# A change to a kernel

A Trainium2 kernel in raw Bass. Each change is traced through the code before it is run; then its result is given, and at the end why.

## The inputs

From the reference program:

~~~python
D_MODEL = 2048
BATCH = 1
SEQ = 256
DEPTH = 1
CHUNK = 64
EPS = 1e-6
NEG_INF = -1e30
D_MIX = D_MODEL
SSD_HEADS = 16
SSD_HEAD_DIM = (D_MIX // 2) // SSD_HEADS
D_SSD = SSD_HEADS * SSD_HEAD_DIM
SSD_GROUPS = 2
D_STATE = 128
CONV_WIDTH = 4
CONV_DIM = D_SSD + 2 * SSD_GROUPS * D_STATE
ATT_HEADS = 16
ATT_KV_HEADS = 2
ATT_HEAD_DIM = (D_MIX - D_SSD) // ATT_HEADS
D_ATT = ATT_HEADS * ATT_HEAD_DIM
D_KV = ATT_KV_HEADS * ATT_HEAD_DIM
WINDOW = 128
WINDOW_CHUNKS = WINDOW // CHUNK
IN_SPLITS = (D_SSD, D_SSD + CONV_DIM, D_SSD + CONV_DIM + SSD_HEADS,
             D_SSD + CONV_DIM + SSD_HEADS + D_ATT,
             D_SSD + CONV_DIM + SSD_HEADS + D_ATT + D_KV)
IN_PROJ_DIM = D_SSD + CONV_DIM + SSD_HEADS + D_ATT + 2 * D_KV
PEER_HEADS = 8
PEER_N_KEYS = 128
PEER_N_EXPERTS = PEER_N_KEYS * PEER_N_KEYS
PEER_QUERY_DIM = 256
PEER_HALF = PEER_QUERY_DIM // 2
PEER_TOPK = 16
PEER_TOKEN_BLOCK = 128
kernel_name = "hybrid_ssd_swa_sink_peer_block"
def setup_inputs(seed: int = 0) -> dict:
    key = jax.random.key(seed)
    ks = jax.random.split(key, 18)
    f32 = jnp.float32
    nl = DEPTH
    def nrm(k, shape, scale):
        return jax.random.normal(k, shape, f32) * scale
    def gain(k, shape):
        return 1.0 + 0.02 * jax.random.normal(k, shape, f32)
    dt0 = jnp.exp(jax.random.uniform(ks[5], (nl, SSD_HEADS), f32, math.log(1e-3), math.log(1e-1)))
    return {
        "x": nrm(ks[0], (BATCH, SEQ, D_MODEL), 1.0),
        "norm1_g": gain(ks[1], (nl, D_MODEL)),
        "w_in": nrm(ks[2], (nl, D_MODEL, IN_PROJ_DIM), D_MODEL ** -0.5),
        "conv_w": nrm(ks[3], (nl, CONV_WIDTH, CONV_DIM), CONV_WIDTH ** -0.5),
        "conv_b": nrm(ks[4], (nl, CONV_DIM), 0.02),
        "dt_bias": dt0 + jnp.log(-jnp.expm1(-dt0)),
        "a_log": jnp.log(jax.random.uniform(ks[6], (nl, SSD_HEADS), f32, 1.0, 16.0)),
        "d_skip": gain(ks[7], (nl, SSD_HEADS)),
        "ssd_norm_g": gain(ks[8], (nl, D_SSD)),
        "attn_sinks": nrm(ks[9], (nl, ATT_HEADS), 0.5),
        "attn_norm_g": gain(ks[10], (nl, D_ATT)),
        "w_out": nrm(ks[11], (nl, D_MIX, D_MODEL), D_MIX ** -0.5),
        "norm2_g": gain(ks[12], (nl, D_MODEL)),
        "peer_wq": nrm(ks[13], (nl, D_MODEL, PEER_HEADS * PEER_QUERY_DIM), D_MODEL ** -0.5),
        "peer_keys": nrm(ks[14], (nl, PEER_HEADS, 2, PEER_N_KEYS, PEER_HALF), PEER_HALF ** -0.5),
        "peer_u": nrm(ks[15], (nl, PEER_N_EXPERTS, D_MODEL), D_MODEL ** -0.5),
        "peer_v": nrm(ks[16], (nl, PEER_N_EXPERTS, D_MODEL), PEER_HEADS ** -0.5),
        "norm_f_g": gain(ks[17], (D_MODEL,)),
    }
def setup_inputs(seed=0):
    import zlib
    import numpy as np
    out = dict(_drawn_inputs(seed))
    spreads = {}
    factors = {'conv_b': 2.71,
     'd_skip': 18.557,
     'ssd_norm_g': 12.06,
     'attn_sinks': 8.0,
     'attn_norm_g': 11.344,
     'norm2_g': 10.62,
     'norm_f_g': 7.97}
    for name, (base, spread) in spreads.items():
        noise = np.random.default_rng([zlib.crc32(name.encode()), seed]).standard_normal(out[name].shape)
        drawn = base * np.exp(spread * noise) if base else spread * noise
        out[name] = __import__('jax').numpy.asarray(drawn.astype(out[name].dtype))
    for name, factor in factors.items():
        out[name] = (out[name] * factor).astype(out[name].dtype)
    return out
~~~

## The kernel

This version passes the check below. Parts that the changes do not touch are left out, as marked.

~~~python
from contextlib import ExitStack
import concourse.bass as bass
from concourse import mybir
F32 = mybir.dt.float32
F32R = mybir.dt.float32r
U32 = mybir.dt.uint32
ALU = mybir.AluOpType
ACT = mybir.ActivationFunctionType
AX = mybir.AxisListType.X
ds = bass.ds
P = 128
T = 256
D = 2048
KT = D // P
TB = T // P
SSD_HEADS, HEAD_DIM, GROUPS = 16, 64, 2
D_SSD = SSD_HEADS * HEAD_DIM
SSD_TILES = D_SSD // P
CONV_W = 4
CONV_TILES = SSD_TILES + 2 * GROUPS
PEER_HEADS, TOPK, N_KEYS = 8, 16, 128
EPS = 1e-6
LOWEST = -3.0e38
BLK = T + P
# ... lines 25 to 30 stand in the diff
C_V_TAB = C_U + N_KEYS
C_END = C_V_TAB + N_KEYS
# ... lines 33 to 37 left out
BATCH_CHUNKS = ROUTE_SPAN * BATCH_STEPS
BATCH = BATCH_STEPS * TOPK
ZERO_CHUNKS = 4
PIECE = 1024
H_PARTS = 4
RING = 4
X_T, H_T, Y_T, SQ, XN = (k * KT * T for k in range(5))
_small = {}
# ... lines 46 to 49 left out
    _small[_name] = (_at, _n)
    _at += _n
SMALL = _at
class Order:
    def __init__(self, eng, sem):
        self.eng, self.sem, self.n, self.here = eng, sem, 0, 0
    def step(self, ins):
        ins.then_inc(self.sem, 1)
        self.n = self.n + 1
        self.here += 1
    def settle(self):
        self.eng.wait_ge(self.sem, self.n)
    def enter(self, i, per):
        self.base, self.per, self.here = self.n, per, 0
        self.n = self.base + i * per
    def leave(self, rounds):
        assert self.here == self.per, (self.here, self.per)
# ... lines 67 to 72 stand in the diff
        def sb(stack, name, cols, dt=F32):
            return stack.enter_context(nc.sbuf_tensor(name, [P, cols], dt))
        def sem(name):
            return ctx.enter_context(nc.semaphore(name))
        raw = sb(ctx, "raw", RING * PIECE)
        high = sb(ctx, "high", RING * PIECE, F32R)
# ... lines 79 to 83 left out
        big = sb(ctx, "big", N_KEYS * T)
        side = sb(ctx, "side", 1536)
        consts = sb(ctx, "consts", 2 * P)
        ident, iota = consts[:, 0:P], consts[:, P:2 * P]
        with ExitStack() as early:
            act_hi = sb(early, "act_hi", KT * T, F32R)
            act_lo = sb(early, "act_lo", KT * T, F32R)
# ... lines 91 to 97 left out
        ps = ctx.enter_context(nc.psum_tensor("ps", [P, 8, 512], F32))
        def view(at, cols):
            return big[:, at:at + cols]
        x_sb, h_sb, y_sb, sq_sb, xn_sb = (view(a, KT * T) for a in (X_T, H_T, Y_T, SQ, XN))
        UP = CONV_W - 1 + T + 1
        CONV_IN, XBC = 20480, 20480 + CONV_TILES * UP
        QZ = XBC + CONV_TILES * T
        conv_in = view(CONV_IN, CONV_TILES * UP).rearrange("p (c u) -> p c u", u=UP)
        X_TOK = H_T
        x_tok = view(X_TOK, TB * D_SSD)
        E_AT = H_T + TB * D_SSD
        expo = [view(E_AT + k * BLK, BLK) for k in range(2)]
        m_sb = [view(E_AT + (2 + k) * BLK, BLK) for k in range(2)]
        xdt = [view(E_AT + 4 * BLK + k * P, P) for k in range(2)]
        TAIL = QZ + KT * T
        cb_m = [view(TAIL + g * BLK, BLK) for g in range(GROUPS)]
        k_t = view(TAIL + 2 * BLK, T)
        v_t = view(TAIL + 2 * BLK + T, T)
# ... lines 116 to 127 stand in the diff
        A3 = A2 + 4 * BLK
        prob_t = [view(A3 + k * 2 * BLK, 2 * BLK).rearrange("p (e m) -> p e m", e=2) for k in range(2)]
# ... lines 130 to 132 left out
        SCORES = QZ
# ... lines 134 to 151 left out
        rs_v, rs_r = (view(XBC + (2 + 3 * k) * T, 3 * T) for k in range(2))
        h_sq = [view(XBC + (8 + k) * T, T) for k in range(2)]
        h_sum = view(XBC + 10 * T, T)
        rstd1 = view(TAIL + 2 * BLK + 3 * T + 4 * SSD_HEADS, T)
        def sm(name, lo=0, n=None):
            at, size = _small[name]
            return side[:, at + lo:at + lo + (size if n is None else n)]
        zeros = side[:, SMALL:SMALL + T]
# ... lines 160 to 165 stand in the diff
        keys_in = sem("keys_in")
        raw_in = [sem(f"raw_in{k}") for k in range(RING)]
        hi_done = sem("hi_done")
        lo_done = sem("lo_done")
        used = sem("used")
        taken = sem("taken")
        squared = sem("squared")
# ... lines 173 to 178 stand in the diff
        tile_ok = sem("tile_ok")
        tile_hi = sem("tile_hi")
# ... lines 181 to 183 left out
        x_summed = sem("x_summed")
        dve_own = sem("dve_own")
        pads_ok = sem("pads_ok")
        conv_ok = sem("conv_ok")
        silu_ok = sem("silu_ok")
# ... lines 189 to 201 stand in the diff
        y_ok = sem("y_ok")
        y_out = sem("y_out")
# ... lines 204 to 230 left out
        last_sq = sem("last_sq")
        last_var = sem("last_var")
# ... lines 233 to 238 stand in the diff
        @block.sync
        def _(sp):
            def load(c, par, src):
                for half in range(2):
                    s = 2 * par + half
                    if not (isinstance(c, int) and c < 2):
                        sp.wait_ge(lo_done, 2 * c + half - 3)
                    sp.dma_start(slot(raw, s), src[:, half * PIECE:(half + 1) * PIECE]).then_inc(raw_in[s], 16)
            def load_all(tab, first, count, extra=None):
                with sp.Fori(0, count // 2) as i:
                    for j in range(2):
                        load(first + 2 * i + j, (first + j) % 2, tab[2 * i + j])
                        if extra:
# ... lines 252 to 268 stand in the diff
                dst = gate_scratch[ds(ZERO_CHUNKS * group, ZERO_CHUNKS)].rearrange("r c t -> c r t")
                src = zeros.rearrange("p (o t) -> p o t", o=1).broadcast_to([P, ZERO_CHUNKS, T])
                sp.dma_start(dst, src).then_inc(cleared, 16)
            sp.wait_ge(zeros_ok, 1)
            load_all(w_out, C_OUT, KT, lambda e, par: clear(e))
            load_all(w_q, C_WQ, 2 * PEER_HEADS, lambda e, par: clear(KT + e))
            sp.wait_ge(taken, C_WQ)
            sp.dma_start(h_scratch, h_sb).then_inc(h_saved, 16)
# ... lines 277 to 293 left out
            for q in range(H_PARTS + 2):
# ... lines 295 to 298 left out
                else:
                    a, b = (q - H_PARTS) * D // 2, (q - H_PARTS + 1) * D // 2
                    sp.dma_start(g_last[:, a:b], g_f[:, a:b]).then_inc(gf_in, 16)
            second_table(H_PARTS + 2, N_KEYS // 2 - 1)
            for tb in range(TB):
                for q in range(2):
                    sp.wait_ge(last_ok, 2 * tb + q + 1)
                    n = D // 2
                    sp.dma_start(out[tb * P:(tb + 1) * P, q * n:(q + 1) * n],
                                 big[:, (2 * tb + q) * n:(2 * tb + q + 1) * n]).then_inc(stored, 16)
# ... lines 309 to 330 stand in the diff
                pool.wait_ge(picks_ok, r // BATCH_STEPS + 1)
                if h:
                    pool.wait_ge(scattered[(h - 1) * TB + tb], 16 * TOPK)
                for at in range(r * TOPK, (r + 1) * TOPK):
                    nc.gpsimd.indirect_dma_start(
                        out=gate_cells, out_offset=bass.IndirectOffsetOnAxis(ap=cells_sb[:, at:at + 1], axis=0),
# ... lines 337 to 392 stand in the diff
                nc.scalar.activation(q_in[j], big[:, ds(QZ + s * T, T)], ACT.Copy,
                                     scale=float(HEAD_DIM) ** -0.5).then_inc(q_ok, 1)
            def take_pt(s, j):
                act.wait_ge(pt_ok, s + 1)
                nc.scalar.activation(prob_t[j], ps[:, 4:6, 0:BLK], ACT.Copy).then_inc(pt_out, 1)
# ... lines 398 to 442 left out
            act.wait_ge(o_out, SSD_TILES)
            square_y(2)
            square_y(3)
            act.wait_ge(mix_ok, 2)
# ... lines 447 to 453 stand in the diff
                cut_high(C_OUT + m + 1, (C_OUT + j + 1) % 2)
# ... lines 455 to 458 left out
                nc.scalar.activation(h_sq[j], h_sb[:, ds(m * T, T)], ACT.Square).then_inc(h_squared, 1)
# ... lines 460 to 525 left out
        def _(dve):
            own = Order(dve, dve_own)
            V = nc.vector
            def cut_low_piece(c, par, half):
                s = 2 * par + half
                dve.wait_ge(hi_done, 2 * c + half + 1)
                V.tensor_tensor(slot(low, s), slot(raw, s), slot(high, s).bitcast(F32),
                                ALU.subtract).then_inc(lo_done, 1)
            def cut_low(c, par):
                for half in range(2):
                    cut_low_piece(c, par, half)
            def newton(v, r):
                t = v
                own.step(V.reciprocal(r, r))
                own.settle()
                own.step(V.scalar_tensor_tensor(out=t, in0=r, scalar=-0.5, in1=v, op0=ALU.mult, op1=ALU.mult))
                own.settle()
                own.step(V.tensor_tensor(t, t, r, ALU.mult))
                own.settle()
                own.step(V.scalar_tensor_tensor(out=r, in0=t, scalar=1.5, in1=r, op0=ALU.add, op1=ALU.mult))
                own.settle()
            def inverse_root(k, v, r, sums):
                dve.wait_ge(summed, k + 1)
                for bank, n, at, width in sums:
                    ins = V.tensor_scalar(v[:, at:at + n], ps[:, bank, 0:n], 1.0 / width, EPS, ALU.mult, ALU.add)
# ... lines 551 to 560 stand in the diff
                    for kk in range(4 * q, 4 * q + 4):
                        ins = scale_tile(kk)
# ... lines 563 to 667 stand in the diff
                V.tensor_tensor(m_sb[p], expo[p], big[:, ds(TAIL + (s // steps) * BLK, BLK)], ALU.mult)
                for b in range(TB):
# ... lines 670 to 672 left out
                ins.then_inc(m_ok, 1)
# ... lines 674 to 680 left out
            def ssd_step(s, j, first=False):
                c = C_Q + s + 1
                for p in range(2):
                    seg(2 * s + p, p)
                cut_low_piece(c, (C_Q + j + 1) % 2, 0)
                weigh(2 * s, 0, s)
                weigh(2 * s + 1, 1, s)
                cut_low_piece(c, (C_Q + j + 1) % 2, 1)
# ... lines 689 to 695 stand in the diff
                for j in range(2):
                    ssd_step(2 * i + j, j)
# ... lines 698 to 746 left out
            half = SSD_TILES // GROUPS
            def scale_y(kk):
                a, b, n = kk * T, (kk + 1) * T, min(kk // half, 2)
# ... lines 750 to 756 stand in the diff
                V.tensor_tensor(lo[:, ds(m * T, T)], y_sb[:, ds(m * T, T)], hi[:, ds(m * T, T)].bitcast(F32),
                                ALU.subtract).then_inc(tile_lo, 1)
# ... lines 759 to 942 left out
            for tb in range(TB):
# ... lines 944 to 948 left out
                for q in range(2):
                    n = D // 2
                    V.scalar_tensor_tensor(
# ... lines 952 to 954 left out
                        op0=ALU.mult, op1=ALU.mult).then_inc(last_ok, 1)
        @block.tensor
# ... lines 957 to 965 stand in the diff
                    pe.wait_ge(lo_done, 2 * c + half + 1)
                    if ready:
# ... lines 968 to 973 stand in the diff
                        mm(acc, wh, a_hi, start=(kk == 0), stop=False)
                        mm(acc, wh, a_lo, start=False, stop=False)
                        ins = mm(acc, wl, a_hi, start=False, stop=(kk == KT - 1))
                    ins.then_inc(used, 1)
                    if midway and half == 0:
                        midway()
            def sum_tiles(bank, lo, tiles, src, start=True, stop=True):
                for n, t in enumerate(tiles):
# ... lines 982 to 1027 stand in the diff
                    pe.wait_ge(y_out, h - 1)
                dst = ps[p * HEAD_DIM:(p + 1) * HEAD_DIM, 4 + p, 0:T]
                mm(dst, xdt[p][:, 0:HEAD_DIM], m_sb[p][:, 0:T], start=True, stop=True)
                mm(dst[:, P:T], xdt[p][:, HEAD_DIM:P], m_sb[p][:, T:BLK], start=False, stop=True,
                   skip_group_check=True).then_inc(y_ok, 1)
            def ssd_step(s, j, first=False):
# ... lines 1034 to 1044 stand in the diff
            for p in range(2):
                y_of(SSD_HEADS - 2 + p, p)
            pe.wait_ge(y_out, SSD_HEADS)
            def logits(s, j):
                pe.wait_ge(q_ok, s + 1)
                for e in range(2):
                    rows = slice(e * HEAD_DIM, (e + 1) * HEAD_DIM)
                    q, kk = q_in[j][rows], k_t[rows]
# ... lines 1053 to 1091 left out
            half = SSD_TILES // GROUPS
            pe.wait_ge(squared, 5)
            sum_tiles(7, 0, range(half), sq_sb).then_inc(summed, 1)
            pe.wait_ge(squared, 6)
            sum_tiles(2, 0, range(2 * half, 3 * half), sq_sb, stop=False)
            pe.wait_ge(squared, 7)
            sum_tiles(2, 0, range(3 * half, KT), sq_sb, start=False)
            pe.wait_ge(squared, 8)
            sum_tiles(3, 0, range(half, 2 * half), sq_sb).then_inc(summed, 1)
            product(C_OUT, C_OUT % 2, ready=(xl_ok, 6, 8))
            product(C_OUT + 1, (C_OUT + 1) % 2)
            with pe.Fori(1, KT // 2) as i:
                for j in range(2):
                    product(C_OUT + 2 * i + j, (C_OUT + j) % 2)
            query = dict(ins_hi=act2_hi, ins_lo=act2_lo)
            product(C_WQ, C_WQ % 2, ready=(tile_lo, KT // 2, KT), **query)
            pe.wait_ge(h_summed, 1)
            sum_tiles(7, 0, [0], h_sum).then_inc(summed, 1)
# ... lines 1110 to 1206 left out
    tri = np.concatenate([causal, np.ones((P, P), f32), causal], axis=1)
# ... lines 1208 to 1236 left out
        args.append(nc.dram_tensor(name, arrays[name].shape, F32, kind="ExternalInput").ap())
# ... lines 1238 to 1241 left out
~~~

## The check

Each version is built for the chip and then run in the instruction-level simulator with its race detector on. The run must end, and the outputs must be finite and agree with the reference within bounds. A version can fail by a data race, a semaphore race, a deadlock, NaN or inf, wrong values, a read of memory that it has not written, or a refusal by the build. The simulator fills memory that was never written with NaN and refuses most reads of bytes that still belong to an earlier tile. The race detector takes semaphore waits and drains, with what follows from them, as order. Queue order serves between TensorE's matmuls and transposes, except in the row-tile case below; on another engine it does not order a compute instruction's write after an earlier compute instruction's read, whatever the distance. It also counts as data races, when nothing orders them, two engines on one PSUM bank and 32-partition quadrant, reads included; two matmuls from different row tiles of one tiling mode into one bank and quadrant; and two Pool instructions in which different Q7 cores both read or both write the same 16 partitions, the cores being counted from each operand's start partition. A wait on an engine's compute instruction covers its earlier compute instructions. Most reads of SBUF or PSUM bytes last written under another tensor's name are refused, padding included.

## Change 1, to the kernel above

~~~diff
--- before.py
+++ after.py
@@ -25,6 +25,7 @@
 N_IN = 1 + CONV_TILES + 2 + 2 * SSD_TILES
 C_DT, C_CONV, C_K, C_V, C_Q = 0, 1, 1 + CONV_TILES, 2 + CONV_TILES, 3 + CONV_TILES
 C_Z = C_Q + SSD_TILES
+BC_TILES = 2 * GROUPS
 C_OUT = N_IN
 C_WQ = C_OUT + KT
 C_U = C_WQ + 2 * PEER_HEADS
@@ -67,6 +68,7 @@
         self.n = self.base + rounds * self.per
 def build(nc, x_t, small, id_iota, w_in, w_out, w_q, keys, u_tab, v_tab, g_f, out):
     h_scratch = nc.dram_tensor("h_scratch", (P, KT * T), F32).ap()
+    cs_scratch = nc.dram_tensor("cs_scratch", (1, SSD_HEADS * BLK), F32).ap()
     gate_scratch = nc.dram_tensor("gate_scratch", (N_KEYS, P, T), F32).ap()
     gate_cells = gate_scratch.rearrange("r c (t o) -> (r c t) o", o=1)
     with ExitStack() as ctx:
@@ -116,12 +118,15 @@
         v_tok = view(TAIL + 2 * BLK + 2 * T, TB * P)
         tok_t = view(TAIL + 2 * BLK + 3 * T, 4 * SSD_HEADS)
         assert TAIL + 2 * BLK + 4 * T + 4 * SSD_HEADS <= N_KEYS * T
-        cs_rows = view(SQ, SSD_HEADS * BLK)
+        cs_all = view(SQ, SSD_HEADS * BLK)
         DT = SQ + SSD_HEADS * BLK
-        dtv = [big[0:SSD_HEADS, DT + k * T:DT + (k + 1) * T] for k in range(6)]
-        cs = big[0:SSD_HEADS, DT + 6 * T:DT + 6 * T + BLK]
-        decay = big[0:SSD_HEADS, DT + 6 * T + BLK:DT + 6 * T + BLK + 1]
-        assert 6 * T + BLK + 1 <= 2048
+        dt_row = big[0:SSD_HEADS, DT:DT + T]
+        cs = big[0:SSD_HEADS, DT + T:DT + T + BLK]
+        decay = big[0:SSD_HEADS, DT + T + BLK:DT + T + BLK + 1]
+        DT_COLS = TB * SSD_HEADS
+        dtv = [view(DT + 2 * T + BLK + k * DT_COLS, DT_COLS) for k in range(5)]
+        dt_t = tok_t[:, 2 * SSD_HEADS:4 * SSD_HEADS]
+        assert 2 * T + BLK + 5 * DT_COLS <= 2048
         q_in = [view(SQ + k * T, T) for k in range(2)]
         A2 = SQ + 2 * T
         prob = [view(A2 + k * 2 * BLK, 2 * BLK).rearrange("p (e m) -> p e m", e=2) for k in range(2)]
@@ -160,6 +165,7 @@
         assert SMALL + T <= 6 * T
         gate_in = [side[:, (2 + k) * T:(3 + k) * T] for k in range(2)]
         w_full = [side[:, (4 + k) * T:(5 + k) * T] for k in range(2)]
+        gain_in = sem("gain_in")
         small_in = sem("small_in")
         consts_in = sem("consts_in")
         x_in = [sem(f"x_in{k}") for k in range(4)]
@@ -173,6 +179,8 @@
         summed = sem("summed")
         var_ok = sem("var_ok")
         root_ok = sem("root_ok")
+        x_hi = sem("x_hi")
+        x_lo = sem("x_lo")
         xn_ok = sem("xn_ok")
         xh_ok = sem("xh_ok")
         xl_ok = sem("xl_ok")
@@ -189,13 +197,20 @@
         dt_neg = sem("dt_neg")
         dt_exp = sem("dt_exp")
         cs_ok = sem("cs_ok")
-        rows_ok = sem("rows_ok")
+        dt_row_ok = sem("dt_row_ok")
+        dt_t_ok = sem("dt_t_ok")
+        dt_ok = sem("dt_ok")
+        cum_ok = sem("cum_ok")
+        cs_saved = sem("cs_saved")
+        cs_in = sem("cs_in")
+        cs_turned = sem("cs_turned")
+        tap_ok = sem("tap_ok")
         tr_ok = sem("tr_ok")
         tok_ok = sem("tok_ok")
         cb_ok = sem("cb_ok")
         cbm_ok = sem("cbm_ok")
-        small_t = sem("small_t")
-        bc_ok = sem("bc_ok")
+        v_turned = sem("v_turned")
+        v_tok_ok = sem("v_tok_ok")
         seg_ok = sem("seg_ok")
         exp_ok = sem("exp_ok")
         m_ok = sem("m_ok")
@@ -233,6 +248,14 @@
         last_root = sem("last_root")
         last_ok = sem("last_ok")
         stored = sem("stored")
+        def conv_tile(k):
+            return (k - 1 + SSD_TILES) % CONV_TILES
+        def convs(c):
+            if c < 4 or c > C_V:
+                return ()
+            if c < 10:
+                return (c - 3,)
+            return (7, 8) if c == 10 else (c - 2,)
         def slot(t, s):
             return t[:, s * PIECE:(s + 1) * PIECE]
         block = ctx.enter_context(nc.Block())
@@ -252,17 +275,27 @@
                             extra(2 * i + j, (first + j) % 2)
                 if count % 2:
                     load(first + count - 1, (first + count - 1) % 2, tab[count - 1])
-            sp.dma_start(side[:, 0:SMALL], small).then_inc(small_in, 16)
+            g_at, g_end = _small["g1"][0], _small["g1"][0] + KT
+            sp.dma_start(side[:, g_at:g_end], small[:, g_at:g_end]).then_inc(gain_in, 16)
             def load_x(k):
                 sp.dma_start(x_sb[:, k * 4 * T:(k + 1) * 4 * T], x_t[:, k * 4 * T:(k + 1) * 4 * T]).then_inc(x_in[k], 16)
+            def load_half(c, half, src):
+                s = 2 * c + half
+                sp.dma_start(slot(raw, s), src[:, half * PIECE:(half + 1) * PIECE]).then_inc(raw_in[s], 16)
             load_x(0)
+            load_half(0, 0, w_in[0])
             load_x(1)
-            load(0, 0, w_in[0])
+            load_half(0, 1, w_in[0])
             load_x(2)
             load_x(3)
-            load(1, 1, w_in[1])
+            bc_first = C_CONV + SSD_TILES
+            load(1, 1, w_in[bc_first])
+            sp.dma_start(side[:, 0:g_at], small[:, 0:g_at]).then_inc(small_in, 16)
+            sp.dma_start(side[:, g_end:SMALL], small[:, g_end:]).then_inc(small_in, 16)
             sp.dma_start(consts[:, :], id_iota).then_inc(consts_in, 16)
-            load_all(w_in[2:N_IN], 2, N_IN - 2)
+            load_all(w_in[bc_first + 1:C_K], 2, BC_TILES - 1)
+            load_all(w_in[C_CONV:bc_first], 1 + BC_TILES, SSD_TILES)
+            load_all(w_in[C_K:N_IN], C_K, N_IN - C_K)
             sp.wait_ge(conv_ok, CONV_TILES)
             sp.dma_start(key_t, keys).then_inc(keys_in, 16)
             def clear(group):
@@ -309,22 +342,11 @@
             sp.wait_ge(stored, 16 * 2 * TB)
         @block.gpsimd
         def _(pool):
-            pool.wait_ge(squared, 4)
-            n, done = KT * T // 2, 0
-            while n >= T:
-                ins = nc.gpsimd.tensor_tensor(out=sq_sb[:, 0:n], in0=sq_sb[:, 0:n], in1=sq_sb[:, n:2 * n], op=ALU.add)
-                ins.then_inc(x_summed, 1)
-                n //= 2
-                done += 1
-                pool.wait_ge(x_summed, done)
             pool.wait_ge(cs_ok, 1)
-            pool.wait_ge(consts_in, 16)
-            h16 = SSD_HEADS
-            nc.gpsimd.tensor_tensor(
-                out=cs_rows[0:h16, :].rearrange("p (h m) -> p h m", h=h16),
-                in0=cs.rearrange("p (o m) -> p o m", o=1).broadcast_to([h16, h16, BLK]),
-                in1=ident[0:h16, 0:h16].rearrange("p (h o) -> p h o", o=1).broadcast_to([h16, h16, BLK]),
-                op=ALU.mult).then_inc(rows_ok, 1)
+            rows = cs_scratch.rearrange("o (h m) -> (o h) m", h=SSD_HEADS)
+            nc.gpsimd.dma_start(rows, cs).then_inc(cs_saved, 16)
+            pool.wait_ge(cs_saved, 16)
+            nc.gpsimd.dma_start(cs_all, cs_scratch.broadcast_to([P, SSD_HEADS * BLK])).then_inc(cs_in, 16)
             pool.wait_ge(cleared, 16 * (N_KEYS // ZERO_CHUNKS))
             for r in range(ROUTE_STEPS):
                 h, tb = r // TB, r % TB
@@ -337,56 +359,85 @@
                         in_=gates_sb[:, at:at + 1], in_offset=None, compute_op=ALU.add).then_inc(scattered[r], 16)
         @block.scalar
         def _(act):
+            def cut_high_piece(c, par, half):
+                s = 2 * par + half
+                act.wait_ge(raw_in[s], 16 * ((c - par) // 2 + 1) if isinstance(c, int) else 8 * (c - par) + 16)
+                if not (isinstance(c, int) and c < 2):
+                    act.wait_ge(used, 2 * c + half - 3)
+                nc.scalar.activation(slot(high, s), slot(raw, s), ACT.Copy).then_inc(hi_done, 1)
             def cut_high(c, par):
                 for half in range(2):
-                    s = 2 * par + half
-                    act.wait_ge(raw_in[s], 16 * ((c - par) // 2 + 1) if isinstance(c, int) else 8 * (c - par) + 16)
-                    if not (isinstance(c, int) and c < 2):
-                        act.wait_ge(used, 2 * c + half - 3)
-                    nc.scalar.activation(slot(high, s), slot(raw, s), ACT.Copy).then_inc(hi_done, 1)
+                    cut_high_piece(c, par, half)
             def take(c, par, dst, func):
                 act.wait_ge(used, 2 * c + 2)
                 nc.scalar.activation(dst, ps[:, par, 0:T], func).then_inc(taken, 1)
             def root(k, v, r):
                 act.wait_ge(var_ok, k + 1)
                 nc.scalar.activation(r, v, ACT.Sqrt).then_inc(root_ok, 1)
-            def round_norm(k):
+            def round_norm():
                 for q in range(4):
-                    act.wait_ge(xn_ok, 4 * k + q + 1)
+                    act.wait_ge(xn_ok, q + 1)
                     a, b = q * 4 * T, (q + 1) * 4 * T
                     nc.scalar.activation(act_hi[:, a:b], xn_sb[:, a:b], ACT.Copy).then_inc(xh_ok, 1)
-            round_norm(0)
-            cut_high(0, 0)
+            act.wait_ge(gain_in, 16)
+            for q in range(4):
+                act.wait_ge(x_in[q], 16)
+                for kk in range(4 * q, 4 * q + 4):
+                    a, b = kk * T, (kk + 1) * T
+                    nc.scalar.activation(act_hi[:, a:b], x_sb[:, a:b], ACT.Copy,
+                                         scale=sm("g1", kk, 1)).then_inc(x_hi, 1)
+                if q < 2:
+                    cut_high_piece(0, 0, q)
+            cut_high(1, 1)
             for q in range(4):
                 a, b = q * 4 * T, (q + 1) * 4 * T
                 nc.scalar.activation(sq_sb[:, a:b], x_sb[:, a:b], ACT.Square).then_inc(squared, 1)
-            cut_high(1, 1)
+            cut_high(2, 0)
+            cut_high(3, 1)
             root(0, rs_v[:, 0:T], rstd1)
-            act.wait_ge(small_in, 16)
-            act.wait_ge(xl_ok, 4)
+            act.wait_ge(small_in, 32)
             nc.scalar.activation(decay, sm("a_log")[0:SSD_HEADS], ACT.Exp).then_inc(dt_exp, 1)
-            act.wait_ge(dt_neg, 1)
-            nc.scalar.activation(dtv[2], dtv[1], ACT.Exp).then_inc(dt_exp, 1)
-            with act.Fori(0, CONV_TILES // 2) as i:
-                for j in range(2):
-                    cut_high(C_CONV + 2 * i + j + 1, (C_CONV + j + 1) % 2)
-            cut_high(C_K + 1, (C_K + 1) % 2)
-            act.wait_ge(conv_ok, CONV_TILES)
-            bc = view(XBC + SSD_TILES * T, 2 * GROUPS * T)
-            nc.scalar.activation(bc, bc, ACT.Silu).then_inc(silu_ok, 1)
-            xs = view(XBC, SSD_TILES * T)
-            nc.scalar.activation(xs, xs, ACT.Silu).then_inc(silu_ok, 1)
-            cut_high(C_V + 1, (C_V + 1) % 2)
-            for b in range(4):
+            cut_high(4, 0)
+            def first_tap(k):
+                m = conv_tile(k)
+                act.wait_ge(taken, k + 1)
+                act.wait_ge(pads_ok, 1)
+                at = _small["conv_w"][0] + m * CONV_W
+                nc.scalar.activation(view(XBC + m * T, T), conv_in[:, m, 0:T], ACT.Identity,
+                                     scale=side[:, at:at + 1], bias=sm("conv_b", m, 1)).then_inc(tap_ok, 1)
+            def silu(k):
+                act.wait_ge(conv_ok, k)
+                t = view(XBC + conv_tile(k) * T, T)
+                nc.scalar.activation(t, t, ACT.Silu).then_inc(silu_ok, 1)
+            def take_tok(b):
                 act.wait_ge(tr_ok, b + 1)
-                nc.scalar.activation(x_tok[:, b * 512:(b + 1) * 512], ps[:, 4 + b, :], ACT.Copy).then_inc(tok_ok, 1)
+                dst = x_tok.rearrange("p (b n) -> p b n", b=TB)[:, :, 2 * b * P:2 * (b + 1) * P]
+                nc.scalar.activation(dst, ps[:, 4 + b, :].rearrange("p (b n) -> p b n", b=TB),
+                                     ACT.Copy).then_inc(tok_ok, 1)
+            for c in range(4, C_Q):
+                cut_high_piece(c + 1, (c + 1) % 2, 0)
+                for k in convs(c):
+                    first_tap(k)
+                cut_high_piece(c + 1, (c + 1) % 2, 1)
+                if c == 5:
+                    act.wait_ge(dt_neg, 1)
+                    nc.scalar.activation(dtv[2], dtv[1], ACT.Exp).then_inc(dt_exp, 1)
+                for k in convs(c - 1):
+                    silu(k)
+                if c > C_K - 1:
+                    take_tok(c - C_K)
             def ssd_step(s, j):
                 c, par = C_Q + s, (C_Q + j) % 2
                 for p in range(2):
                     act.wait_ge(seg_ok, 2 * s + p + 1)
                     nc.scalar.activation(expo[p], expo[p], ACT.Exp).then_inc(exp_ok, 1)
                 cut_high(c + 1, 1 - par)
-            with act.Fori(0, SSD_TILES // 2) as i:
+            silu(CONV_TILES)
+            ssd_step(0, 0)
+            take_tok(2)
+            ssd_step(1, 1)
+            take_tok(3)
+            with act.Fori(1, SSD_TILES // 2) as i:
                 for j in range(2):
                     ssd_step(2 * i + j, j)
             def scale_q(s, j):
@@ -447,7 +498,7 @@
             square_y(1)
             root(1, rs_v[:, 0:T], rs_r[:, 0:T])
             root(2, rs_v[:, T:], rs_r[:, T:])
-            round_norm(1)
+            round_norm()
             def round_tile(m, dst, src):
                 nc.scalar.activation(dst[:, ds(m * T, T)], src[:, ds(m * T, T)], ACT.Copy).then_inc(tile_hi, 1)
             def out_step(m, j):
@@ -551,10 +602,10 @@
                 ins.then_inc(var_ok, 1)
                 dve.wait_ge(root_ok, k + 1)
                 newton(v, r)
-            def scale_and_cut(k, scale_tile, after_first=None):
+            def scale_and_cut(scale_tile, after_first):
                 def low_part(q):
                     a, b = q * 4 * T, (q + 1) * 4 * T
-                    dve.wait_ge(xh_ok, 4 * k + q + 1)
+                    dve.wait_ge(xh_ok, q + 1)
                     V.tensor_tensor(act_lo[:, a:b], xn_sb[:, a:b], act_hi[:, a:b].bitcast(F32),
                                     ALU.subtract).then_inc(xl_ok, 1)
                 for q in range(4):
@@ -563,105 +614,145 @@
                     ins.then_inc(xn_ok, 1)
                     if q:
                         low_part(q - 1)
-                    elif after_first:
+                    else:
                         after_first()
                 low_part(3)
-            def take(c, par, dst, r, rows=P):
+            def take(c, bank, dst, r, rows=P):
                 dve.wait_ge(used, 2 * c + 2)
-                V.tensor_tensor(dst, ps[0:rows, par, 0:T], r[0:rows], ALU.mult).then_inc(taken, 1)
+                V.tensor_tensor(dst, ps[0:rows, bank, 0:T], r[0:rows], ALU.mult).then_inc(taken, 1)
             V.memset(zeros, 0.0).then_inc(zeros_ok, 1)
-            dve.wait_ge(small_in, 16)
-            def gain_x(kk):
-                if kk % 4 == 0:
-                    dve.wait_ge(x_in[kk // 4], 16)
-                a, b = kk * T, (kk + 1) * T
-                return V.tensor_scalar(xn_sb[:, a:b], x_sb[:, a:b], sm("g1", kk, 1), None, ALU.mult)
-            scale_and_cut(0, gain_x)
-            cut_low(0, 0)
+            for q in range(4):
+                for kk in range(4 * q, 4 * q + 4):
+                    a, b = kk * T, (kk + 1) * T
+                    dve.wait_ge(x_hi, kk + 1)
+                    V.scalar_tensor_tensor(out=act_lo[:, a:b], in0=x_sb[:, a:b], scalar=sm("g1", kk, 1),
+                                           in1=act_hi[:, a:b].bitcast(F32), op0=ALU.mult,
+                                           op1=ALU.subtract).then_inc(x_lo, 1)
+                if q < 2:
+                    cut_low_piece(0, 0, q)
             V.memset(conv_in[:, :, 0:CONV_W - 1], 0.0).then_inc(pads_ok, 1)
             cut_low(1, 1)
-            inverse_root(0, rs_v[:, 0:T], rstd1, [(7, T, 0, D)])
-            take(0, 0, dtv[0], rstd1, rows=SSD_HEADS)
+            quarter = lambda q: sq_sb[:, q * 4 * T:(q + 1) * 4 * T]
+            dve.wait_ge(squared, 2)
+            own.step(V.tensor_tensor(quarter(0), quarter(0), quarter(1), ALU.add))
+            dve.wait_ge(squared, 4)
+            own.step(V.tensor_tensor(quarter(2), quarter(2), quarter(3), ALU.add))
+            cut_low(2, 0)
+            own.settle()
+            V.tensor_tensor(quarter(0), quarter(0), quarter(2), ALU.add).then_inc(x_summed, 1)
+            cut_low(3, 1)
+            var = rs_v[:, 0:T]
+            dve.wait_ge(summed, 1)
+            V.tensor_scalar(var, ps[:, 7, 0:T], 1.0 / D, EPS, ALU.mult, ALU.add).then_inc(var_ok, 1)
+            dve.wait_ge(root_ok, 1)
+            newton(var, rstd1)
             h16 = SSD_HEADS
-            dve.wait_ge(taken, 1)
-            own.step(V.tensor_scalar(dtv[0], dtv[0], sm("dt_bias")[0:h16], None, ALU.add))
-            own.step(V.memset(dtv[5], 1.0))
+            def take_chunk(c):
+                if c == 0:
+                    take(0, 0, dt_row, rstd1, rows=h16)
+                    dve.wait_ge(small_in, 32)
+                    dve.wait_ge(taken, 1)
+                    V.tensor_scalar(dt_row, dt_row, sm("dt_bias")[0:h16], None, ALU.add).then_inc(dt_row_ok, 1)
+                elif c < C_K:
+                    m = conv_tile(c)
+                    take(c, c + 2 if c in (2, 3) else c % 2, conv_in[:, m, CONV_W - 1:CONV_W - 1 + T], rstd1)
+                else:
+                    take(c, c % 2, k_t if c == C_K else v_t, rstd1)
+            x, n, e, r, p = dtv
+            s1, s2, top = n, e, r
+            def dt_step(k):
+                own.settle()
+                if k == 0:
+                    dve.wait_ge(dt_t_ok, 1)
+                    own.step(V.tensor_copy(x, ps[:, 6, 0:DT_COLS]))
+                elif k == 1:
+                    V.scalar_tensor_tensor(out=n, in0=x, scalar=-1.0, in1=x, op0=ALU.mult,
+                                           op1=ALU.min).then_inc(dt_neg, 1)
+                elif k == 2:
+                    own.step(V.tensor_scalar(x, x, 0.0, None, ALU.max))
+                elif k == 3:
+                    dve.wait_ge(dt_exp, 2)
+                    own.step(V.tensor_scalar(r, e, 2.0, None, ALU.add))
+                elif k == 4:
+                    own.step(V.reciprocal(r, r))
+                elif k == 5:
+                    own.step(V.tensor_tensor(s1, e, r, ALU.mult))
+                elif k == 6:
+                    own.step(V.tensor_tensor(s2, s1, s1, ALU.mult))
+                elif k == 7:
+                    own.step(V.tensor_scalar(p, s2, 1.0 / 17, None, ALU.mult))
+                elif k < 15:
+                    own.step(V.scalar_tensor_tensor(out=p, in0=p, scalar=1.0 / (2 * (15 - k) + 1), in1=s2,
+                                                    op0=ALU.add, op1=ALU.mult))
+                elif k == 15:
+                    own.step(V.scalar_tensor_tensor(out=p, in0=p, scalar=1.0, in1=s1, op0=ALU.add, op1=ALU.mult))
+                elif k == 16:
+                    V.scalar_tensor_tensor(out=dt_t, in0=p, scalar=2.0, in1=x, op0=ALU.mult,
+                                           op1=ALU.add).then_inc(dt_ok, 1)
+            def tap(k, w):
+                m = conv_tile(k)
+                at = _small["conv_w"][0] + m * CONV_W + w
+                dst = view(XBC + m * T, T)
+                if w == 1:
+                    dve.wait_ge(tap_ok, k)
+                return V.scalar_tensor_tensor(out=dst, in0=conv_in[:, m, w:w + T], scalar=side[:, at:at + 1],
+                                              in1=dst, op0=ALU.mult, op1=ALU.add)
+            DT_AT = {5: 0, 6: 3, 7: 9, 8: 15}
+            for c in range(4):
+                if c < 3:
+                    take_chunk(c)
+                else:
+                    cut_low(4, 0)
+            for c in range(4, C_Q):
+                first = DT_AT[c] if c in DT_AT else 17
+                cut_low_piece(c + 1, (c + 1) % 2, 0)
+                if first < 17:
+                    dt_step(first)
+                cut_low_piece(c + 1, (c + 1) % 2, 1)
+                if first < 17:
+                    dt_step(first + 1)
+                take_chunk(c - 1)
+                if c in (5, 6, 7):
+                    dt_step(first + 2)
+                for k in convs(c):
+                    own.step(tap(k, 1))
+                    if c in (6, 7):
+                        dt_step(first + 3)
+                    own.settle()
+                    own.step(tap(k, 2))
+                    if c in (6, 7):
+                        dt_step(first + 4)
+                    own.settle()
+                    tap(k, 3).then_inc(conv_ok, 1)
+                    if c in (6, 7):
+                        dt_step(first + 5)
+                if c == 10:
+                    dve.wait_ge(cum_ok, 1)
+                    dve.wait_ge(dt_exp, 1)
+                    V.tensor_scalar(cs, ps[0:h16, 6, P:P + BLK], decay, -1.0, ALU.mult, ALU.mult).then_inc(cs_ok, 1)
+                if c == 11:
+                    for g in range(GROUPS):
+                        dve.wait_ge(cb_ok, g + 1)
+                        V.tensor_tensor(cb_m[g], ps[:, 2 + g, 0:BLK], sm("tri"), ALU.mult).then_inc(cbm_ok, 1)
+                if c == 13:
+                    dve.wait_ge(cs_turned, 1)
+                    own.step(V.tensor_copy(tok_t[:, 0:2 * h16], ps[:, 2, 0:2 * h16]))
+            dve.wait_ge(cbm_ok, GROUPS)
+            dve.wait_ge(dt_ok, 1)
+            dve.wait_ge(cs_in, 16)
             own.settle()
-            own.step(V.tensor_scalar(dtv[1], dtv[0], -1.0, None, ALU.mult))
-            own.settle()
-            V.tensor_tensor(dtv[1], dtv[1], dtv[0], ALU.min).then_inc(dt_neg, 1)
-            dve.wait_ge(dt_exp, 2)
-            own.step(V.tensor_scalar(dtv[3], dtv[2], 2.0, None, ALU.add))
-            own.settle()
-            own.step(V.reciprocal(dtv[3], dtv[3]))
-            own.settle()
-            own.step(V.tensor_tensor(dtv[1], dtv[2], dtv[3], ALU.mult))
-            own.settle()
-            own.step(V.tensor_tensor(dtv[2], dtv[1], dtv[1], ALU.mult))
-            own.settle()
-            own.step(V.tensor_scalar(dtv[3], dtv[2], 1.0 / 17, None, ALU.mult))
-            own.settle()
-            for k in range(7, 0, -1):
-                own.step(V.scalar_tensor_tensor(out=dtv[3], in0=dtv[3], scalar=1.0 / (2 * k + 1), in1=dtv[2],
-                                                op0=ALU.add, op1=ALU.mult))
-                own.settle()
-            own.step(V.scalar_tensor_tensor(out=dtv[3], in0=dtv[3], scalar=1.0, in1=dtv[1],
-                                            op0=ALU.add, op1=ALU.mult))
-            own.step(V.tensor_scalar(dtv[0], dtv[0], 0.0, None, ALU.max))
-            own.settle()
-            dt = dtv[4]
-            own.step(V.scalar_tensor_tensor(out=dt, in0=dtv[3], scalar=2.0, in1=dtv[0], op0=ALU.mult, op1=ALU.add))
-            own.settle()
-            own.step(V.tensor_scalar(dtv[3], dt, decay, -1.0, ALU.mult, ALU.mult))
-            own.settle()
-            own.step(V.tensor_tensor_scan(cs[:, 0:T], dtv[5], dtv[3], 0.0, ALU.mult, ALU.add))
-            V.tensor_tensor_scan(cs[:, T:BLK], dtv[5][:, 0:P], dtv[3][:, P:T], 0.0, ALU.mult,
-                                 ALU.add).then_inc(cs_ok, 1)
-            with dve.Fori(0, CONV_TILES // 2) as i:
-                own.enter(i, 3 * 2)
-                for j in range(2):
-                    m = 2 * i + j
-                    c, par = C_CONV + 2 * i + j, (C_CONV + j) % 2
-                    cut_low(c + 1, 1 - par)
-                    take(c, par, big[:, ds(CONV_IN + CONV_W - 1 + m * UP, T)], rstd1)
-                    dve.wait_ge(taken, c + 1)
-                    wc, bc = _small["conv_w"][0], _small["conv_b"][0]
-                    dst = big[:, ds(XBC + m * T, T)]
-                    for w in range(CONV_W):
-                        src = big[:, ds(CONV_IN + w + m * UP, T)]
-                        tap = side[:, ds(wc + w + m * CONV_W, 1)]
-                        if w == 0:
-                            ins = V.tensor_scalar(dst, src, tap, side[:, ds(bc + m, 1)], ALU.mult, ALU.add)
-                        else:
-                            ins = V.scalar_tensor_tensor(out=dst, in0=src, scalar=tap, in1=dst,
-                                                         op0=ALU.mult, op1=ALU.add)
-                        if w < CONV_W - 1:
-                            own.step(ins)
-                            own.settle()
-                    ins.then_inc(conv_ok, 1)
-            own.leave(CONV_TILES // 2)
-            cut_low(C_K + 1, (C_K + 1) % 2)
-            take(C_K, C_K % 2, k_t, rstd1)
-            cut_low(C_V + 1, (C_V + 1) % 2)
-            take(C_V, C_V % 2, v_t, rstd1)
-            for g in range(GROUPS):
-                dve.wait_ge(cb_ok, g + 1)
-                V.tensor_tensor(cb_m[g], ps[:, 2 + g, 0:BLK], sm("tri"), ALU.mult).then_inc(cbm_ok, 1)
-            dve.wait_ge(small_t, 1)
-            V.tensor_copy(tok_t, ps[:, 2, 0:4 * h16])
-            V.tensor_copy(v_tok, ps[:, 3, 0:TB * P]).then_inc(small_t, 1)
-            dve.wait_ge(small_t, 2)
-            dve.wait_ge(cbm_ok, GROUPS)
-            dve.wait_ge(tok_ok, 4)
             def seg(h, p):
-                dve.wait_ge(bc_ok, h + 1)
+                if not (isinstance(h, int) and h < 2):
+                    dve.wait_ge(m_ok, h - 1)
                 for b, (lo, hi) in enumerate(((0, T), (T, BLK))):
-                    ins = V.tensor_scalar(expo[p][:, lo:hi], ps[:, 2 + p, lo:hi],
+                    ins = V.tensor_scalar(expo[p][:, lo:hi], big[:, ds(SQ + lo + h * BLK, hi - lo)],
                                           big[:, ds(TAIL + 2 * BLK + 3 * T + b * h16 + h, 1)], 0.0,
                                           ALU.subtract, ALU.min)
                 ins.then_inc(seg_ok, 1)
             def weigh(h, p, s):
                 dve.wait_ge(exp_ok, h + 1)
+                if isinstance(h, int):
+                    dve.wait_ge(tok_ok, s // 2 + 1)
                 if not (isinstance(h, int) and h < 2):
                     dve.wait_ge(y_ok, h - 1)
                 steps = SSD_TILES // GROUPS
@@ -689,7 +780,13 @@
                 if not first:
                     for p in range(2):
                         y_take(2 * s - 2 + p, s - 1, p)
+                if first:
+                    take_chunk(C_V)
                 take(c - 1, (C_Q + j) % 2, big[:, ds(QZ + s * T, T)], rstd1)
+                if isinstance(s, int) and s == 1:
+                    dve.wait_ge(v_turned, 1)
+                    V.tensor_copy(v_tok, ps[:, 3, 0:TB * P]).then_inc(v_tok_ok, 1)
+                    dve.wait_ge(tok_ok, 4)
             for s in range(2):
                 ssd_step(s, s, s == 0)
             with dve.Fori(1, SSD_TILES // 2) as i:
@@ -750,7 +847,7 @@
                 return V.scalar_tensor_tensor(out=xn_sb[:, a:b], in0=y_sb[:, a:b], scalar=sm("g_mix", kk, 1),
                                               in1=rs_r[:, n * T:(n + 1) * T], op0=ALU.mult, op1=ALU.mult)
             inverse_root(1, rs_v[:, 0:T], rs_r[:, 0:T], [(7, T, 0, D_SSD // GROUPS)])
-            scale_and_cut(1, scale_y, lambda: inverse_root(
+            scale_and_cut(scale_y, lambda: inverse_root(
                 2, rs_v[:, T:], rs_r[:, T:], [(3, T, 0, D_SSD // GROUPS), (2, T, T, D - D_SSD)]))
             def tile_low(m, k, hi, lo):
                 dve.wait_ge(tile_hi, k + 1)
@@ -957,9 +1054,12 @@
         def _(pe):
             mm = nc.tensor.matmul
             def product(c, par, midway=None, ins_hi=None, ins_lo=None, ready=None):
-                if not (isinstance(c, int) and c < 2):
+                early = isinstance(c, int) and c < 6
+                if early and c > 3:
+                    pe.wait_ge(taken, c - 3)
+                elif not early:
                     pe.wait_ge(taken, c - 1)
-                acc = ps[:, par, 0:T]
+                acc = ps[:, c + 2 if early and c in (2, 3) else par, 0:T]
                 src_hi, src_lo = (act_hi, act_lo) if ins_hi is None else (ins_hi, ins_lo)
                 for half in range(2):
                     s = 2 * par + half
@@ -968,6 +1068,8 @@
                         pe.wait_ge(ready[0], ready[1 + half])
                     for k in range(8):
                         kk = 8 * half + k
+                        if early and c == 0:
+                            pe.wait_ge(x_lo, kk + 1)
                         a_hi, a_lo = src_hi[:, kk * T:(kk + 1) * T], src_lo[:, kk * T:(kk + 1) * T]
                         wh = high[:, s * PIECE + k * P:s * PIECE + (k + 1) * P]
                         wl = low[:, s * PIECE + k * P:s * PIECE + (k + 1) * P]
@@ -982,46 +1084,70 @@
                     ins = mm(ps[:, bank, lo:lo + T], sm("ones"), src[:, t * T:(t + 1) * T],
                              start=start and n == 0, stop=stop and n == len(tiles) - 1, skip_group_check=True)
                 return ins
-            product(0, 0, ready=(xl_ok, 2, 4))
-            pe.wait_ge(small_in, 16)
-            pe.wait_ge(x_summed, 4)
-            sum_tiles(7, 0, [0], sq_sb).then_inc(summed, 1)
-            for c in range(1, 3):
-                product(c, c % 2)
-            with pe.Fori(0, (C_Q - 3) // 2) as i:
-                for j in range(2):
-                    product(3 + 2 * i + j, (3 + j) % 2)
-            pe.wait_ge(silu_ok, 1)
+            def sum_x():
+                pe.wait_ge(small_in, 32)
+                pe.wait_ge(x_summed, 1)
+                sum_tiles(7, 0, range(4), sq_sb).then_inc(summed, 1)
             tile = lambda n: view(XBC + n * T, T)
-            for g in range(GROUPS):
-                b_t, c_t = tile(SSD_TILES + g), tile(SSD_TILES + GROUPS + g)
-                mm(ps[:, 2 + g, 0:T], b_t[:, 0:P], c_t, start=True, stop=True)
-                mm(ps[:, 2 + g, T:BLK], b_t[:, P:T], c_t[:, P:T], start=True, stop=True).then_inc(cb_ok, 1)
-            pe.wait_ge(silu_ok, 2)
-            pe.wait_ge(consts_in, 16)
-            for b in range(4):
-                for n in range(4):
-                    tb, ch = (4 * b + n) // SSD_TILES, (4 * b + n) % SSD_TILES
-                    ins = nc.tensor.transpose(ps[:, 4 + b, n * P:(n + 1) * P], tile(ch)[:, tb * P:(tb + 1) * P], ident)
+            h16 = SSD_HEADS
+            def turn_dt():
+                pe.wait_ge(dt_row_ok, 1)
+                pe.wait_ge(consts_in, 16)
+                for tb in range(TB):
+                    ins = nc.tensor.transpose(ps[:, 6, tb * h16:(tb + 1) * h16], dt_row[:, tb * P:(tb + 1) * P],
+                                              ident[0:h16, 0:h16])
+                ins.then_inc(dt_t_ok, 1)
+            def cumulate():
+                pe.wait_ge(dt_ok, 1)
+                cum, tri = ps[0:h16, 6, P:P + BLK], sm("tri")
+                mm(cum[:, 0:T], dt_t[:, 0:h16], tri[:, 0:T], start=True, stop=False, skip_group_check=True)
+                mm(cum[:, P:T], dt_t[:, h16:2 * h16], tri[:, 0:P], start=False, stop=True, skip_group_check=True)
+                mm(cum[:, T:BLK], dt_t[:, h16:2 * h16], tri[:, 0:P], start=False, stop=True,
+                   skip_group_check=True).then_inc(cum_ok, 1)
+            def c_by_b():
+                pe.wait_ge(silu_ok, BC_TILES)
+                for g in range(GROUPS):
+                    b_t, c_t = tile(SSD_TILES + g), tile(SSD_TILES + GROUPS + g)
+                    mm(ps[:, 2 + g, 0:T], b_t[:, 0:P], c_t, start=True, stop=True)
+                    mm(ps[:, 2 + g, T:BLK], b_t[:, P:T], c_t[:, P:T], start=True, stop=True).then_inc(cb_ok, 1)
+            def turn_cs():
+                pe.wait_ge(cs_ok, 1)
+                pe.wait_ge(cbm_ok, GROUPS)
+                for n, rows in enumerate((cs[:, 0:P], cs[:, T:BLK])):
+                    ins = nc.tensor.transpose(ps[:, 2, n * h16:(n + 1) * h16], rows, ident[0:h16, 0:h16])
+                ins.then_inc(cs_turned, 1)
+            def turn_x(b):
+                pe.wait_ge(silu_ok, BC_TILES + 2 * b + 2)
+                for tb in range(TB):
+                    for n in range(2):
+                        at = (2 * tb + n) * P
+                        ins = nc.tensor.transpose(ps[:, 4 + b, at:at + P], tile(2 * b + n)[:, tb * P:(tb + 1) * P], ident)
                 ins.then_inc(tr_ok, 1)
-            pe.wait_ge(cs_ok, 1)
-            pe.wait_ge(cbm_ok, GROUPS)
-            h16 = SSD_HEADS
-            for n, rows in enumerate((cs[:, 0:P], cs[:, T:BLK], dtv[4][:, 0:P], dtv[4][:, P:T])):
-                nc.tensor.transpose(ps[:, 2, n * h16:(n + 1) * h16], rows, ident[0:h16, 0:h16])
-            pe.wait_ge(taken, C_V + 1)
-            for tb in range(TB):
-                ins = nc.tensor.transpose(ps[:, 3, tb * P:(tb + 1) * P], v_t[:, tb * P:(tb + 1) * P], ident)
-            ins.then_inc(small_t, 1)
-            pe.wait_ge(rows_ok, 1)
-            pe.wait_ge(small_t, 2)
-            pe.wait_ge(tok_ok, 4)
-            def spread(h, p):
-                if not (isinstance(h, int) and h < 2):
-                    pe.wait_ge(seg_ok, h - 1)
-                mm(ps[:, 2 + p, 0:BLK], sm("ones")[0:h16, :], cs_rows_at(h), start=True, stop=True).then_inc(bc_ok, 1)
-            def cs_rows_at(h):
-                return big[0:h16, ds(SQ + h * BLK, BLK)]
+            def turn_v():
+                pe.wait_ge(taken, C_V + 1)
+                for tb in range(TB):
+                    ins = nc.tensor.transpose(ps[:, 3, tb * P:(tb + 1) * P], v_t[:, tb * P:(tb + 1) * P], ident)
+                ins.then_inc(v_turned, 1)
+            product(0, 0)
+            product(1, 1)
+            product(2, 0, sum_x)
+            product(3, 1)
+            product(4, 0)
+            turn_dt()
+            product(5, 1)
+            with pe.Fori(3, 5) as i:
+                for j in range(2):
+                    product(2 * i + j, j)
+            cumulate()
+            product(10, 0)
+            c_by_b()
+            product(11, 1)
+            product(12, 0)
+            turn_cs()
+            turn_x(0)
+            product(C_K, C_K % 2)
+            turn_x(1)
+            product(C_V, C_V % 2)
             def y_of(h, p):
                 pe.wait_ge(m_ok, h + 1)
                 if not (isinstance(h, int) and h < 2):
@@ -1034,11 +1160,12 @@
                 if not first:
                     for p in range(2):
                         y_of(2 * s - 2 + p, p)
-                for p in range(2):
-                    spread(2 * s + p, p)
                 product(C_Q + s, (C_Q + j) % 2)
-            for s in range(2):
-                ssd_step(s, s, s == 0)
+            ssd_step(0, 0, True)
+            turn_x(2)
+            turn_v()
+            ssd_step(1, 1)
+            turn_x(3)
             with pe.Fori(1, SSD_TILES // 2) as i:
                 for j in range(2):
                     ssd_step(2 * i + j, j)
~~~

### Trace

1. Hunks in order.
 - Constants: `BC_TILES = 4`; DRAM `cs_scratch`.
 - `cs_rows` becomes `cs_all` (all partitions). `dt_row`, `cs` and `decay` sit on 16 rows. `dtv` becomes five [128, 32] tiles, and `dt_t` lies in `tok_t[:, 32:64]`.
 - New semaphores; `conv_tile`, `convs`.
 - SP: split gain, small and weight loads, with B/C tiles first.
 - Pool: the squares' sum and the row expansion go; two DMAs bring `cs` to `cs_all`.
 - ACT: x is rounded with gain; `first_tap`, `silu`, `take_tok` are spread over chunks.
 - DVE: low part of x, sums of squares, `dt_step` pieces, taps, `cs`, `seg` from `cs_all`.
 - PE: banks 4 and 5 for chunks 2 and 3; `turn_dt`, `cumulate`, `c_by_b`, `turn_cs`, `turn_x`, `turn_v`.

2. Sizes. CONV_TILES = 12, so C_K = 13, C_V = 14, C_Q = 15. `2 * T + BLK + 5 * DT_COLS` = 512 + 384 + 160 = 1056, under 2048. `cs_all` takes 6144 columns of SQ, and DT starts at SQ + 6144, inside the last quarter of `sq_sb`. That quarter is last read by the `quarter(2) + quarter(3)` own step. `own.settle()` follows it before any write of `dt_row` or `dtv`, so that reuse closes.

3. Are the sums right? DVE leaves four tiles in quarter 0, `sum_tiles(7, 0, range(4), sq_sb)` adds them, and PE waits `x_summed` 1. Bank 7 is read once into `var`. The later `turn_x(3)` in bank 7 waits `silu_ok` 12, which follows DVE's `conv_ok`, issued after that read was covered by the waits in `newton`. Closed.

4. Chunk banks. Chunks 0 to 5 use banks 0, 1, 4, 5, 0, 1. `product(4)` waits `taken` 1 and `product(5)` waits `taken` 2, which are the old readers of banks 0 and 1. Chunk 6 waits `taken` 5 and so covers chunk 4 in bank 0. DVE takes chunk 2 from bank 4 and chunk 3 from bank 5, matching `c + 2`. `turn_x(0)` and `turn_x(1)` come after those takes.

5. Does `cumulate` lose a term? The first matmul has `start=True` on columns 128 to 383 of bank 6, rows 0 to 15. The second adds onto columns 256 to 383, whose bits are set. The third writes 384 to 511, whose bits the first cleared: the Trainium skill's PSUM page states that the clear covers the whole bank and that a matmul without `first_mm` overwrites where the bit is clear. The results match the old scans: a running sum over 256, then the second block alone. `decay` and -1 follow in the DVE read. Columns 0 to 31 were copied by DVE long before, with `dt_ok` between.

6. `turn_x` against `y_of` in banks 4 and 5. `y_of(1, 1)` writes bank 5 and waits `m_ok` 2. `weigh` waits `exp_ok`, which ACT raises after `take_tok(1)`, the reader of bank 5. A wait on an engine's compute instruction covers its earlier compute instructions, so this closes.

7. Deadlock around the first steps. DVE step 0 takes C_V and C_Q; PE runs `product(C_Q)` needing `taken` 14, which the c = 14 trip supplies by taking chunk 13. `turn_v` waits `taken` 15, from `take_chunk(C_V)`. At s = 1 DVE waits `tok_ok` 4; ACT needs `tr_ok` 4 after `product(C_Q + 1)`, which needs only earlier work. No cycle appears.

8. Now `dt_step` by hand on DVE. `DT_AT` gives c = 5: steps 0, 1, 2; c = 6: 3 to 8; c = 7: 9 to 14; c = 8: 15, 16. Every step is covered once. At c = 5 the queue is:
 - `cut_low_piece(6, 0, 0)`, waiting `hi_done` 13.
 - Step 0: `own.step(V.tensor_copy(x, ps[:, 6, 0:DT_COLS]))`.
 - `cut_low_piece(6, 0, 1)`, waiting `hi_done` 14.
 - Step 1: settle on the copy, then `out=n, in0=x, ... in1=x` with `.then_inc(dt_neg, 1)`.
 - `take_chunk(4)`, waiting `used` 10.
 - Step 2: settle, then `V.tensor_scalar(x, x, 0.0, None, ALU.max)`.

9. What orders step 1's read of `x` before step 2's write of `x`? Step 1 increments `dt_neg`, not `dve_own`, so `own.n` is unchanged. The settle at step 2 waits for the same value already met at step 1, namely the copy's. It says nothing about step 1.

10. Could `used` 10 carry that order? It is the last increment of `product(4)`, which PE issues before `turn_dt`; step 0 already waited for `dt_t_ok`, which comes later. `used` 10 therefore cannot depend on step 1. The ACT route starts at `act.wait_ge(dt_neg, 1)` and returns through `dt_exp` 2, but DVE waits for that only in step 3, at c = 6. In the old code `max` on `dtv[0]` stood after `dve.wait_ge(dt_exp, 2)`, which covered the `min` that read it. The new order removes that cover.

11. Does queue order on VectorE suffice? The check says that outside TensorE it does not order a write after an earlier read, at any distance. The one instruction between them, the take of chunk 4, increments `taken`, and DVE waits for no `taken` value there. The Trainium skill's VectorE page likewise calls the DRAIN a start gap, not a data-visibility fence. The 32 columns of `x` on all 128 partitions are thus read and rewritten with nothing the detector accepts in between.

12. Remaining places, briefly. `seg` adds `m_ok` h - 1 before rewriting `expo`, covering the old reader. Steps 5 and 6 rewrite `n` and `e` after `dt_exp` 2 and settled steps. Taps 1, 2 and 3 have settles between them. `cs` waits `cum_ok` and `dt_exp`; the Pool DMAs wait `cs_ok` and then `cs_saved`.

13. Weighing. The values should come out right and no cycle or bad operand shows. The unordered pair on `x` at c = 5 is in straight-line code and met on every schedule, so a reported data race between steps 1 and 2 of `dt_step` is the forecast.

Verdict before the run: it fails with a data race (chance of passing: 10 in 100).

### Result

The version deadlocked.

~~~text
DeadlockException: Deadlock detected!
simulate(): machine quiescent with 46 timeline(s) still parked — deadlock:
  core 0 I-1861: parked on SemWait { wait: SyncWait { sync_type: semaphore, id: 125, ant_name: Some("tile_ok"), wait_mode: sem_ge_imm, wait_value: Some(1), wait_reg: None }, receive_overhead_ns: 8 }
  core 0 I-3595: parked on SemWait { wait: SyncWait { sync_type: semaphore, id: 114, ant_name: Some("used"), wait_mode: sem_ge_imm, wait_value: Some(64), wait_reg: None }, receive_overhead_ns: 7 }
  core 0 I-613: parked on SemWait { wait: SyncWait { sync_type: semaphore, id: 175, ant_name: Some("cleared"), wait_mode: sem_ge_imm, wait_value: Some(512), wait_reg: None }, receive_overhead_ns: 8 }
  core 0 I-6610: parked on SemWait { wait: SyncWait { sync_type: semaphore, id: 124, ant_name: Some("xl_ok"), wait_mode: sem_ge_imm, wait_value: Some(6), wait_reg: None }, receive_overhead_ns: 29 }
[cut]
~~~

## Trying a fix

I-6610 waits for `xl_ok` 6. That number belongs to PE's `product(C_OUT, C_OUT % 2, ready=(xl_ok, 6, 8))`. Before, `scale_and_cut` ran twice, four `xl_ok` increments each. The change moves the input's low parts to `x_lo`, so only the call with `scale_y` is left and `xl_ok` ends at 4. C_OUT is 31, so `used` 64 = 2 * 31 + 2 is this product's end; `tile_ok` 1 and `cleared` 512 likely wait behind it. The message is cut. The unchanged PE line needs counts 2 and 4; extra increments would be artificial. Its printed partners, `xn_ok` and `xh_ok`, were rebased. The race forecast in steps 9 to 11 is separate: step 2 of `dt_step` overwrites `x` without waiting for `dt_neg`, so that wait is added.

~~~diff
--- before.py
+++ after.py
@@ -670,4 +670,5 @@
                                            op1=ALU.min).then_inc(dt_neg, 1)
                 elif k == 2:
+                    dve.wait_ge(dt_neg, 1)
                     own.step(V.tensor_scalar(x, x, 0.0, None, ALU.max))
                 elif k == 3:
@@ -1226,5 +1227,5 @@
             pe.wait_ge(squared, 8)
             sum_tiles(3, 0, range(half, 2 * half), sq_sb).then_inc(summed, 1)
-            product(C_OUT, C_OUT % 2, ready=(xl_ok, 6, 8))
+            product(C_OUT, C_OUT % 2, ready=(xl_ok, 2, 4))
             product(C_OUT + 1, (C_OUT + 1) % 2)
             with pe.Fori(1, KT // 2) as i:
~~~

Each half of the product needs eight tiles, or two quarters, so counts 2 and 4 cover exactly the low parts it reads, and through `xh_ok` the high ones. The `dt_neg` wait is met by an earlier VectorE instruction, so it adds no cycle and orders the read of `x` before its rewrite. What remains is a fault in code the deadlock kept from running, or a race reported only at the end; the other printed counts agree. Chance of passing: 88 in 100.

The patched version passed the check.

The run confirms the count: with `ready=(xl_ok, 2, 4)` the product starts and the check passes, which cures the deadlock with nothing of the change given up. The deadlocked run had passed both steps without the wait on `dt_neg` and no race was reported, so the try's "race" stays unproven and the wait is likely more order than the check needs. That `tile_ok` and `cleared` wait behind the product rests partly on left-out lines. The patched version was not run on a chip.

## Why change 1 failed

The rule that decides the case follows from the code: a wait for at least a count never ends when that count is above the total of all increments. Before the change, the pass over x supplied the first four increments and the pass over y the rest, which kept the unchanged `ready=` counts reachable. A chip would hang too: the Trainium skill's page on debugging hangs lists unsatisfiable semaphore waits as a cause.

The trace in hindsight. No step visited `product(C_OUT, ..., ready=(xl_ok, 6, 8))`. Step 7 looked for a deadlock only around the first steps, and step 1 did not name the hunks that drop `k` from `round_norm` and `scale_and_cut`. Counting the increments of `xl_ok` that remain would have shown it.

Steps 9 to 13 forecast a reported data race on `x` between `dt_step` 1 and 2. The result was a deadlock, which came long after both steps had run with the detector on and without the added wait, and no race on that pair was reported. The printed lines show no wait that covers the read. Even granted the race, it did not excuse leaving the later waits uncounted.

Step 2 misplaced `DT`: `sq_sb` holds `KT * T` = 4096 columns, so SQ + 6144 lies 2048 columns into `xn_sb`, not in the last quarter of `sq_sb`, and the reuse that the step closed is not the one that exists there.

To carry over. When a change removes one of several producers that raise a cumulative semaphore, total its remaining increments and compare them with every wait on it, including waits in unchanged lines and those passed as arguments such as `ready=`.
